# Output-projection norm sums moved to the vector engine, a dedicated last value block, and a re-split and reordered output tail

A Trainium2 kernel in raw Bass, reviewed for correctness before it was run.

## The reference

~~~python
import math
import jax, jax.numpy as jnp
from jax import lax
import numpy as np
D_MODEL = 2048
BATCH = 1
SEQ = 256
DEPTH = 1
N_META = 16
BLOCK_Q = 128
ROPE_THETA = 500000.0
EPS = 1e-6
N_DIFF_HEADS = 8
DIFF_HEAD_DIM = 64
DIFF_V_DIM = 2 * DIFF_HEAD_DIM
DIFF_ROT_DIM = DIFF_HEAD_DIM // 4
N_FOX_HEADS = 8
FOX_HEAD_DIM = 128
N_BRANCH = 2
DIFF_QK_W = N_DIFF_HEADS * 2 * DIFF_HEAD_DIM
DIFF_V_W = N_DIFF_HEADS * DIFF_V_DIM
FOX_W = N_FOX_HEADS * FOX_HEAD_DIM
W_IN_SPLITS = (DIFF_QK_W, DIFF_QK_W, DIFF_V_W, FOX_W, FOX_W, FOX_W, N_FOX_HEADS, D_MODEL, D_MODEL)
W_IN_COLS = sum(W_IN_SPLITS)
PEER_HEADS = 8
PEER_N_KEYS = 128
PEER_N_EXPERTS = PEER_N_KEYS * PEER_N_KEYS
PEER_KEY_DIM = 128
PEER_HALF = PEER_KEY_DIM // 2
PEER_TOPK = 16
PEER_CHUNK = 128
kernel_name = 'hybrid_diff_fox_peer_meta'
def rms_norm(x, g):
    x32 = x.astype(jnp.float32)
    y = x32 * lax.rsqrt(jnp.mean(x32 * x32, axis=-1, keepdims=True) + EPS)
    return (y * g.astype(jnp.float32)).astype(x.dtype)
def rope_tables(length, rot_dim):
    inv = ROPE_THETA ** (-jnp.arange(0, rot_dim, 2, dtype=jnp.float32) / rot_dim)
    ang = jnp.arange(length, dtype=jnp.float32)[:, None] * inv[None, :]
    return jnp.cos(ang), jnp.sin(ang)
def partial_rope(x, cos, sin):
    half = cos.shape[-1]
    r = 2 * half
    shape = (1, cos.shape[0]) + (1,) * (x.ndim - 3) + (half,)
    c, s = cos.reshape(shape), sin.reshape(shape)
    xr = x[..., :r].astype(jnp.float32)
    x1, x2 = xr[..., :half], xr[..., half:]
    rot = jnp.concatenate([x1 * c - x2 * s, x2 * c + x1 * s], axis=-1).astype(x.dtype)
    return jnp.concatenate([rot, x[..., r:]], axis=-1)
def block_ranges(length):
    n_blocks = (length - N_META) // BLOCK_Q
    return [(0, N_META)] + [(N_META + i * BLOCK_Q, N_META + (i + 1) * BLOCK_Q) for i in range(n_blocks)]
def causal_mask(lo, hi):
    qpos = jnp.arange(lo, hi)
    kpos = jnp.arange(hi)
    return kpos[None, :] <= qpos[:, None]
def diff_attention(q1, q2, k1, k2, v, lam):
    scale = DIFF_HEAD_DIM ** -0.5
    outs = []
    for lo, hi in block_ranges(q1.shape[1]):
        mask = causal_mask(lo, hi)
        def probs(q, k):
            s = jnp.einsum('bqhd,bkhd->bhqk', q[:, lo:hi], k[:, :hi]).astype(jnp.float32) * scale
            return jax.nn.softmax(jnp.where(mask, s, -jnp.inf), axis=-1)
        p = probs(q1, k1) - lam * probs(q2, k2)
        outs.append(jnp.einsum('bhqk,bkhd->bqhd', p.astype(v.dtype), v[:, :hi]))
    return jnp.concatenate(outs, axis=1)
def forgetting_attention(q, k, v, cum_logf):
    scale = FOX_HEAD_DIM ** -0.5
    outs = []
    for lo, hi in block_ranges(q.shape[1]):
        mask = causal_mask(lo, hi)
        s = jnp.einsum('bqhd,bkhd->bhqk', q[:, lo:hi], k[:, :hi]).astype(jnp.float32) * scale
        s = s + cum_logf[:, :, lo:hi, None] - cum_logf[:, :, None, :hi]
        p = jax.nn.softmax(jnp.where(mask, s, -jnp.inf), axis=-1)
        outs.append(jnp.einsum('bhqk,bkhd->bqhd', p.astype(v.dtype), v[:, :hi]))
    return jnp.concatenate(outs, axis=1)
def split_cols(y, sizes):
    points, acc = [], 0
    for sz in sizes[:-1]:
        acc += sz
        points.append(acc)
    return jnp.split(y, points, axis=-1)
def peer(h, w_query, sub_keys, expert_u, expert_v):
    b, length, d = h.shape
    t = h.reshape(b * length, d)
    n_tok = t.shape[0]
    q = (t @ w_query).reshape(n_tok, PEER_HEADS, 2, PEER_HALF)
    s = jnp.einsum('thcd,hcnd->thcn', q, sub_keys).astype(jnp.float32)
    v1, i1 = lax.top_k(s[:, :, 0], PEER_TOPK)
    v2, i2 = lax.top_k(s[:, :, 1], PEER_TOPK)
    cand = (v1[..., :, None] + v2[..., None, :]).reshape(n_tok, PEER_HEADS, PEER_TOPK * PEER_TOPK)
    best, j = lax.top_k(cand, PEER_TOPK)
    e_idx = (jnp.take_along_axis(i1, j // PEER_TOPK, axis=-1) * PEER_N_KEYS
             + jnp.take_along_axis(i2, j % PEER_TOPK, axis=-1))
    gate = jax.nn.softmax(best, axis=-1)
    pad = (-n_tok) % PEER_CHUNK
    tp = jnp.pad(t, ((0, pad), (0, 0))).reshape(-1, PEER_CHUNK, d)
    ep = jnp.pad(e_idx, ((0, pad), (0, 0), (0, 0))).reshape(-1, PEER_CHUNK, PEER_HEADS, PEER_TOPK)
    gp = jnp.pad(gate, ((0, pad), (0, 0), (0, 0))).reshape(-1, PEER_CHUNK, PEER_HEADS, PEER_TOPK)
    def chunk(args):
        tc, ec, gc = args
        u_sel = expert_u[ec]
        a = jax.nn.gelu(jnp.einsum('cd,chkd->chk', tc, u_sel).astype(jnp.float32), approximate=False)
        w = (gc * a).astype(tc.dtype)
        return jnp.einsum('chk,chkd->cd', w, expert_v[ec])
    out = lax.map(chunk, (tp, ep, gp))
    return out.reshape(-1, d)[:n_tok].reshape(b, length, d)
def setup_inputs(seed: int = 0) -> dict:
    key = jax.random.key(seed)
    ks = jax.random.split(key, 24)
    f32 = jnp.float32
    nrm = lambda k, shape, sc: jax.random.normal(k, shape, f32) * sc
    L_ = DEPTH
    return {
        'x': nrm(ks[0], (BATCH, SEQ, D_MODEL), 1.0),
        'meta_tokens': nrm(ks[1], (N_META, D_MODEL), 1.0),
        'norm_mix_g': 1.0 + nrm(ks[2], (L_, D_MODEL), 0.02),
        'w_in': nrm(ks[3], (L_, D_MODEL, W_IN_COLS), D_MODEL ** -0.5),
        'b_forget': 2.0 + nrm(ks[4], (L_, N_FOX_HEADS), 0.5),
        'b_gate': nrm(ks[5], (L_, N_BRANCH, D_MODEL), 0.02),
        'diff_q_norm_g': 1.0 + nrm(ks[6], (L_, DIFF_HEAD_DIM), 0.02),
        'diff_k_norm_g': 1.0 + nrm(ks[7], (L_, DIFF_HEAD_DIM), 0.02),
        'fox_q_norm_g': 1.0 + nrm(ks[8], (L_, FOX_HEAD_DIM), 0.02),
        'fox_k_norm_g': 1.0 + nrm(ks[9], (L_, FOX_HEAD_DIM), 0.02),
        'lambda_q1': nrm(ks[10], (L_, DIFF_HEAD_DIM), 0.1),
        'lambda_k1': nrm(ks[11], (L_, DIFF_HEAD_DIM), 0.1),
        'lambda_q2': nrm(ks[12], (L_, DIFF_HEAD_DIM), 0.1),
        'lambda_k2': nrm(ks[13], (L_, DIFF_HEAD_DIM), 0.1),
        'diff_subln_g': 1.0 + nrm(ks[14], (L_, DIFF_V_DIM), 0.02),
        'w_branch_diff': nrm(ks[15], (L_, DIFF_V_W, D_MODEL), DIFF_V_W ** -0.5),
        'w_branch_fox': nrm(ks[16], (L_, FOX_W, D_MODEL), FOX_W ** -0.5),
        'w_out': nrm(ks[17], (L_, D_MODEL, D_MODEL), D_MODEL ** -0.5),
        'norm_peer_g': 1.0 + nrm(ks[18], (L_, D_MODEL), 0.02),
        'peer_w_query': nrm(ks[19], (L_, D_MODEL, PEER_HEADS * PEER_KEY_DIM), D_MODEL ** -0.5),
        'peer_sub_keys': nrm(ks[20], (L_, PEER_HEADS, 2, PEER_N_KEYS, PEER_HALF), PEER_HALF ** -0.5),
        'peer_expert_u': nrm(ks[21], (L_, PEER_N_EXPERTS, D_MODEL), D_MODEL ** -0.5),
        'peer_expert_v': nrm(ks[22], (L_, PEER_N_EXPERTS, D_MODEL), PEER_HEADS ** -0.5),
    }
def reference(x, meta_tokens, norm_mix_g, w_in, b_forget, b_gate, diff_q_norm_g, diff_k_norm_g,
              fox_q_norm_g, fox_k_norm_g, lambda_q1, lambda_k1, lambda_q2, lambda_k2, diff_subln_g,
              w_branch_diff, w_branch_fox, w_out, norm_peer_g, peer_w_query, peer_sub_keys,
              peer_expert_u, peer_expert_v):
    b = x.shape[0]
    meta = jnp.broadcast_to(meta_tokens.astype(x.dtype)[None], (b, N_META, D_MODEL))
    h_res = jnp.concatenate([meta, x], axis=1)
    length = h_res.shape[1]
    cos, sin = rope_tables(length, DIFF_ROT_DIM)
    for l in range(DEPTH):
        h = rms_norm(h_res, norm_mix_g[l])
        dq, dk, dv, fq, fk, fv, f_logit, g_a, g_b = split_cols(h @ w_in[l], W_IN_SPLITS)
        dq = partial_rope(rms_norm(dq.reshape(b, length, N_DIFF_HEADS, 2, DIFF_HEAD_DIM), diff_q_norm_g[l]), cos, sin)
        dk = partial_rope(rms_norm(dk.reshape(b, length, N_DIFF_HEADS, 2, DIFF_HEAD_DIM), diff_k_norm_g[l]), cos, sin)
        dv = dv.reshape(b, length, N_DIFF_HEADS, DIFF_V_DIM)
        lam_init = 0.8 - 0.6 * math.exp(-0.3 * l)
        lam = (jnp.exp(jnp.sum(lambda_q1[l].astype(jnp.float32) * lambda_k1[l].astype(jnp.float32)))
               - jnp.exp(jnp.sum(lambda_q2[l].astype(jnp.float32) * lambda_k2[l].astype(jnp.float32)))
               + lam_init)
        o_diff = diff_attention(dq[..., 0, :], dq[..., 1, :], dk[..., 0, :], dk[..., 1, :], dv, lam)
        o_diff = rms_norm(o_diff, diff_subln_g[l]) * (1.0 - lam_init)
        y_diff = o_diff.reshape(b, length, DIFF_V_W) @ w_branch_diff[l]
        fq = rms_norm(fq.reshape(b, length, N_FOX_HEADS, FOX_HEAD_DIM), fox_q_norm_g[l])
        fk = rms_norm(fk.reshape(b, length, N_FOX_HEADS, FOX_HEAD_DIM), fox_k_norm_g[l])
        fv = fv.reshape(b, length, N_FOX_HEADS, FOX_HEAD_DIM)
        log_f = jax.nn.log_sigmoid((f_logit + b_forget[l]).astype(jnp.float32))
        cum_logf = jnp.transpose(jnp.cumsum(log_f, axis=1), (0, 2, 1))
        o_fox = forgetting_attention(fq, fk, fv, cum_logf)
        y_fox = o_fox.reshape(b, length, FOX_W) @ w_branch_fox[l]
        merged = jax.nn.sigmoid(g_a + b_gate[l, 0]) * y_diff + jax.nn.sigmoid(g_b + b_gate[l, 1]) * y_fox
        h_res = h_res + merged @ w_out[l]
        h2 = rms_norm(h_res, norm_peer_g[l])
        h_res = h_res + peer(h2, peer_w_query[l], peer_sub_keys[l], peer_expert_u[l], peer_expert_v[l])
    return h_res[:, N_META:]
_drawn_inputs = setup_inputs
def setup_inputs(seed=0):
    import zlib
    import numpy as np
    out = dict(_drawn_inputs(seed))
    spreads = {}
    factors = {'b_gate': 5.61,
     'diff_q_norm_g': 3.004,
     'diff_k_norm_g': 3.153,
     'fox_q_norm_g': 17.527,
     'fox_k_norm_g': 18.597,
     'lambda_q1': 6.328,
     'diff_subln_g': 9.302,
     'norm_peer_g': 11.389}
    for name, (base, spread) in spreads.items():
        noise = np.random.default_rng([zlib.crc32(name.encode()), seed]).standard_normal(out[name].shape)
        drawn = base * np.exp(spread * noise) if base else spread * noise
        out[name] = __import__('jax').numpy.asarray(drawn.astype(out[name].dtype))
    for name, factor in factors.items():
        out[name] = (out[name] * factor).astype(out[name].dtype)
    return out
~~~

## The kernel before

This version passed the check below.

Parts that the change does not touch are left out, as marked.

~~~python
import numpy as np
from contextlib import ExitStack
import concourse.bass as bass
from concourse import mybir
F32 = mybir.dt.float32
F32R = mybir.dt.float32r
U32 = mybir.dt.uint32
BF16 = mybir.dt.bfloat16
ACT = mybir.ActivationFunctionType
ALU = mybir.AluOpType
AX = mybir.AxisListType
ds = bass.ds
P = 128
D = 2048
KC = D // P
META = 16
T = 256
L = META + T
HEADS = 8
PER_HEAD = 10
NK = 128
TOPK = 16
NSEL = HEADS * TOPK
TD = 192
TS = T - TD
NS = TOPK // 2
ROWS = HEADS * NS
RING = 3
EPS = 1e-6
LAM_INIT = 0.2
HALF = 1024
NEG = -1e30
LOWEST = -3.0e38
B_W_IN = HEADS * PER_HEAD
B_BRANCH, B_OUT, B_QUERY, B_U, B_V = KC, KC, HEADS, NK, NK
F_BRANCH = B_W_IN
F_OUT = F_BRANCH + B_BRANCH
F_QUERY = F_OUT + B_OUT
F_U = F_QUERY + B_QUERY
F_V = F_U + B_U
BLOCKS = F_V + B_V
PIECES = [(0, 2), (2, 4), (4, 8), (8, 12), (12, 16)]
STARTS = {a: n for n, (a, b) in enumerate(PIECES)}
QK_AT = {"dq": (0, T), "dk": (T, L), "fq": (T + L, T), "fk": (2 * T + L, L)}
QK_W = 2 * (T + L)
PAIRS = (0, 2, 6, 7, 8, 9)
KEYS = (META + P, META + 2 * P)
SC_W = sum(KEYS)
CONSTS = [("mean2048", P), ("eps", 1), ("rope_cos", T + L), ("rope_sin", T + L), ("mask", SC_W), ("mean64", P),
          ("mean128", P), ("ident", P), ("one", 1), ("rows01", 3),
          ("iota16", TOPK), ("token", 2), ("coef", 4)]
FIRST_CONSTS = P + 1
PARAMS = [("g_mix", KC), ("g_peer", KC), ("b_gate", 2 * KC), ("g_dq", 1), ("g_dk", 1), ("g_fq", 1), ("g_fk", 1),
# ... lines 54 to 114 left out
def hybrid_layer(nc, stream, u_cols, u_rows, v_rows, x_t, params, consts, h1_rows, gates_at, out):
    with ExitStack() as ctx:
        def sb(name, cols, dt=F32):
            return ctx.enter_context(nc.sbuf_tensor(name, [P, cols], dt))
        def sem(name):
            return ctx.enter_context(nc.semaphore(name))
# ... lines 121 to 126 left out
        psum = ctx.enter_context(nc.psum_tensor("psum", [P, 8 * 512], F32))
# ... lines 128 to 143 left out
        MID = NK * T // 2
# ... lines 145 to 156 left out
        C = {n: c_sb[:, a:a + w] for n, (a, w) in c_at.items()}
# ... lines 158 to 237 left out
        W = arena[:, 0:NK * TD].rearrange("p (c t) -> p c t", c=NK)
# ... lines 239 to 246 left out
        W_AT = (2 * KC * T, 0)
# ... lines 248 to 252 left out
        TURN = 15
        ROUTES = 2 * HEADS
        LO_SPLIT = B_U - 24
        BEFORE = 12
# ... lines 257 to 274 left out
        ROUTE_STEPS = {m: [(t, k) for t in range(ROUTES) for k in range(8) if route_at(t, k) == m]
                       for m in range(-BEFORE, 2 * B_U)}
        GATE_STEPS = {route_at(t, 7) + 3: t for t in range(ROUTES)}
        ROW_STEPS = {row_at(n): n for n in range(2 * ROWS)}
        assert len(ROW_STEPS) == 2 * ROWS
        h1_low, h1_high, res, low_rows = arena[:, D:2 * D], arena[:, 2 * D:3 * D], got[0], got[1]
        U_BANKS = (0, 1, 2, 3)
        def score_bank(h, c):
            return bank(2 + c, h % 2 * 2 * NK, 2 * NK)
        def f(ap):
            return ap.bitcast(F32)
        block_landed = [sem(f"block_landed{s}") for s in range(3)]
        landed = [sem(f"half_landed{s}") for s in range(4)]
        hi_done, lo_done, half_done = sem("hi_done"), sem("lo_done"), sem("half_multiplied")
        bank_free = sem("bank_free")
        low_copied, low_added = sem("x_lo_half_copied"), sem("x_lo_half_added")
        loaded, x_loaded = sem("constants_loaded"), [sem(f"x_loaded{n}") for n in range(4)]
        first_loaded, params_loaded, sums_done = sem("first_constants_loaded"), sem("params_loaded"), sem("sums_done")
        wf_split, wf_rest = sem("forget_weights_hi"), sem("forget_weights_lo")
        sq_done, ms_done, std_done = sem("squares_done"), sem("mean_square_done"), sem("std_done")
        h2_weighted = sem("h2_weighted")
        normed, split_hi, split_lo = sem("normed"), sem("x_hi_done"), sem("x_lo_done")
        forget_ps, forget_z, forget_e = sem("forget_logits"), sem("forget_z"), sem("forget_ln")
        forget_abs, cum_done, cum_moved, lam_dots, lam_exp = (
            sem("forget_abs"), sem("cum_done"), sem("cum_moved"), sem("lambda_dots"), sem("lambda_exp"))
        dve_s, act_s = sem("vector_chain"), sem("scalar_chain")
        head_ms, head_std, head_normed = sem("head_mean_square"), sem("head_std"), sem("head_normed")
        rot_done, roped = sem("rope_swapped"), sem("roped")
        cum_fixed, scored, masked, exped = sem("cum_rows_fixed"), sem("scored"), sem("masked"), sem("exponentials")
        prob_ready, vt_done, v_ready = sem("probabilities"), sem("v_transposed"), sem("v_ready")
        pt_done, pt_ready, pv_done, o_ready = sem("p_transposed"), sem("p_ready"), sem("pv_done"), sem("heads_out")
        sig_done, key_scores, scores_sb = sem("sigmoids"), sem("head_key_scores"), sem("head_scores_in_sbuf")
        rows_ps, rows_act, rows_out = sem("h1_rows_psum"), sem("h1_rows_in_sbuf"), sem("h1_rows_stored")
        sc_ready, sc_taken, best_ready, best_exp = (
            sem("head_scores_ready"), sem("head_scores_taken"), sem("head_best_ready"), sem("head_best_exp"))
        padding_set = sem("padding_set")
        zero_set, zeroed, picked = sem("zeros_set"), sem("gates_zeroed"), [sem(f"picks_ready{b}") for b in range(2)]
        moved = [sem(f"picks_moved{n}") for n in range(2)]
        x_rows_ps, x_doubled = sem("sparse_rows_psum"), sem("sparse_tokens_doubled")
        row_in, row_used = [sem(f"expert_rows_in{n}") for n in range(RING)], sem("expert_rows_used")
        low_part = sem("x_lo_products")
        dots_act, acc_zero = sem("sparse_gelu"), sem("accumulator_zeroed")
        acc_in, acc_moved, sparse_out, low_sb, low_products = (
            sem("accumulator_in"), sem("accumulator_moved"), sem("sparse_rows_summed"), sem("low_rows_in_sbuf"),
            sem("low_rows_multiplied"))
        res_sb = sem("high_rows_in_sbuf")
        scattered = [sem(f"gates_scattered{b}") for b in range(2)]
        first_gates = [sem(f"first_gates_in{n}") for n in range(2)]
        gates_in, scaled = [sem(f"gates_in{n}") for n in range(2)], sem("weights_gated")
        o_ms, o_std_done, heads_normed = sem("head_out_mean_square"), sem("head_out_std"), sem("head_out_normed")
        w_hi, w_lo = sem("expert_weight_hi"), sem("expert_weight_lo")
        rows_back = [sem(f"h1_rows_back{n}") for n in range(2)]
        out_sb, stored = sem("out_in_sbuf"), sem("stored")
        block = ctx.enter_context(nc.Block())
        def hi_half(act, base, k):
            s = k % 4
            act.wait_ge(landed[s], base * 4 + 16 * (k // 4 + 1))
            nc.scalar.activation(whi[:, s * HALF:(s + 1) * HALF], raw[:, s * HALF:(s + 1) * HALF],
                                 ACT.Copy).then_inc(hi_done, 1)
        def lo_half(dve, base, k):
            s = k % 4
            dve.wait_ge(hi_done, base + k + 1)
            nc.vector.tensor_tensor(wlo[:, k % 2 * HALF:(k % 2 + 1) * HALF], raw[:, s * HALF:(s + 1) * HALF],
                                    f(whi[:, s * HALF:(s + 1) * HALF]), ALU.subtract).then_inc(lo_done, 1)
        def hi_block(act, b):
            act.wait_ge(block_landed[b % 3], 16 * (b // 3 + (b % 3 == 2)))
            nc.scalar.activation(whi[:, b % 2 * D:(b % 2 + 1) * D], slots[b % 3], ACT.Copy).then_inc(hi_done, 2)
        def lo_block(dve, b):
            dve.wait_ge(hi_done, 2 * F_U + 2 * b + 2)
            dve.wait_ge(half_done, 2 * F_U + 2 * b - 2)
            halves = [t.rearrange("p (z n) -> p z n", z=2) for t in (slots[b % 3], f(whi[:, b % 2 * D:(b % 2 + 1) * D]))]
            if LO_SPLIT <= b < B_U:
                for z in range(2):
                    nc.vector.tensor_tensor(lows[b % 2][:, z], *(t[:, z] for t in halves), ALU.subtract).then_inc(lo_done, 1)
            else:
                nc.vector.tensor_tensor(lows[b % 2], *halves, ALU.subtract).then_inc(lo_done, 2)
        @block.sync
        def _(sp):
# ... lines 353 to 366 left out
            with sp.Fori(0, F_U // 2 - 1) as i:
                for s in range(4):
                    sp.wait_ge(lo_done, i * 4 + (s + 1))
                    load(i * 4 + (4 + s), s)
            def load_block(b):
# ... lines 372 to 375 left out
            def move_picks(h):
# ... lines 377 to 380 left out
                for dst, side in ((dense, 0), (sparse, 1)):
                    for j in range(2):
                        sp.dma_start(dst[j * TS:(j + 1) * TS, :, at],
                                     mixed[h][side * TS:(side + 1) * TS, :, j * NS:(j + 1) * NS]).then_inc(moved[h % 2], 16)
            for s in range(4):
                n = 2 * F_U - 4 + s
                sp.wait_ge(lo_done, n + 1)
                load(n + 4, s)
                if s == 2:
# ... lines 390 to 392 left out
            for n in range(B_U + B_V - 3):
                sp.wait_ge(lo_done, 2 * F_U + 2 * n + 2)
                load_block(n + 3)
                for h in range(HEADS):
# ... lines 397 to 399 left out
                if c == 1:
                    sp.wait_ge(row_used, ROWS)
                    sp.dma_start(acc[TS:P, :], h1_rows[TS:P, D:2 * D]).then_inc(acc_in, 16)
                if c == B_V - 6:
                    sp.wait_ge(row_used, 2 * ROWS)
                    sp.dma_start(res[TS:P, :], acc[0:TS, :]).then_inc(acc_moved, 16)
                if c % 2 == 0 and 0 <= c < B_V - 4:
                    sp.wait_ge(scaled, c + 2)
                    load_gates(c // 2 + 2)
            sp.dma_start(h1_high[0:TS, :], h1_rows[0:TS, D:2 * D]).then_inc(rows_back[1], 16)
            sp.dma_start(h1_low, h1_rows[:, 0:D]).then_inc(rows_back[0], 16)
            sp.wait_ge(sparse_out, 1)
            sp.dma_start(out[TD:T, :], res[TS:P, :]).then_inc(stored, 16)
            for n in range(4):
                sp.wait_ge(out_sb, n + 1)
                sp.dma_start(out[0:P, n * 512:(n + 1) * 512], arena[:, n * 512:(n + 1) * 512]).then_inc(stored, 16)
            for n in range(2):
                sp.wait_ge(out_sb, 5 + n)
                sp.dma_start(out[P:TD, n * HALF:(n + 1) * HALF],
                             res[0:TS, n * HALF:(n + 1) * HALF]).then_inc(stored, 16)
            sp.wait_ge(stored, 16 * 7)
            sp.wait_ge(rows_out, 16)
        @block.tensor
        def _(pe):
            mm = nc.tensor.matmul
            def mul_half(base, k, acc, hi, lo, start, stop, split={}):
                s = k % 4
                pe.wait_ge(hi_done, base + k + 1)
                for c in range(8):
                    if c in split:
                        pe.wait_ge(split_lo, split[c])
                    w = whi[:, s * HALF + c * P:s * HALF + (c + 1) * P]
                    mm(acc, w, hi[c], start=start and c == 0, stop=False)
                    mm(acc, w, lo[c], start=False, stop=False)
                pe.wait_ge(lo_done, base + k + 1)
                s = k % 2
                for c in range(8):
                    last = mm(acc, wlo[:, s * HALF + c * P:s * HALF + (c + 1) * P], hi[c],
                              start=False, stop=stop and c == 7)
                last.then_inc(half_done, 1)
            def pair_half(base, k, b, both, hi, start, stop, split={}):
                s = k % 4
                pe.wait_ge(hi_done, base + k + 1)
                for c in range(8):
                    if c in split:
                        pe.wait_ge(split_lo, split[c])
                    mm(bank(b), whi[:, s * HALF + c * P:s * HALF + (c + 1) * P], both[c], start=start and c == 0, stop=False)
                pe.wait_ge(lo_done, base + k + 1)
                s = k % 2
                for c in range(8):
                    last = mm(bank(b, 0, T), wlo[:, s * HALF + c * P:s * HALF + (c + 1) * P], hi[c],
                              start=False, stop=stop and c == 7)
                last.then_inc(half_done, 1)
            def pair_block(base, k, b_free, b, both, hi, split=None):
                pe.wait_ge(bank_free, b_free)
                first, second = {}, {}
                if split is not None:
# ... lines 457 to 460 left out
            def mul_block(base, k, b_free, acc, hi, lo, split=None):
                pe.wait_ge(bank_free, b_free)
                first, second = {}, {}
                if split is not None:
# ... lines 465 to 484 left out
            with pe.Fori(0, HEADS) as i:
# ... lines 486 to 491 left out
                for p in range(PER_HEAD):
# ... lines 493 to 522 left out
                    if p in (5, 6):
                        j, b = p - 5, (7, 5)[p - 5]
                        pe.wait_ge(bank_free, i * PER_HEAD + p + 2)
                        nc.tensor.transpose(psum[0:META, b * 512:b * 512 + P], vT[j][:, 0:META], C["ident"])
                        for n in range(2):
# ... lines 528 to 544 left out
                    if p in (8, 9):
# ... lines 546 to 549 left out
                        if j:
                            mm(bank(7, 0, T), C["mean128"], o_sq, start=True, stop=True).then_inc(o_ms, 1)
                        mm(bank(2, j * T, T), v[j][:, 0:P], pT[j][:, 0:T], start=True, stop=False)
                        mm(bank(2, j * T, T), v[j][:, P:2 * P], pT[j][:, T:2 * T], start=False, stop=False)
                        mm(bank(2, j * T + P, P), v[j][:, 2 * P:3 * P], pT[j][:, 2 * T:2 * T + P],
                           start=False, stop=True).then_inc(pv_done, 1)
            hi, both = [yhi[:, k, :] for k in range(KC)], [y_both[:, k] for k in range(KC)]
            def branch_block(i, q, split):
                pe.wait_ge(bank_free, i * 2 + (F_BRANCH + q + 1))
                base = i * 4 + 2 * F_BRANCH
                pair_half(base, 2 * q, 2 + q % 2, both[0:8], hi[0:8], True, True, split[0])
                pair_half(base, 2 * q + 1, q % 2, both[8:16], hi[8:16], True, True, split[1])
            branch_block(0, 0, ({0: 6, 2: 7, 4: 8}, {0: 9, 4: 10}))
            branch_block(0, 1, ({}, {}))
            with pe.Fori(0, B_BRANCH // 2 - 1) as i:
                for q in range(2, 4):
                    branch_block(i, q, ({}, {}))
            def h1_square(k, n, start, stop):
                pe.wait_ge(sq_done, n)
                return mm(bank(7, 0, T), C["mean2048"], h2_sq[:, ds(k, 1), :].rearrange("p a t -> p (a t)"),
                          start=start, stop=stop, skip_group_check=True)
            for q in range(2):
                pair_block(2 * F_OUT, 2 * q, F_OUT + q + 1, q, both, hi, None if q else 10)
            h1_square(0, 5, True, False)
            with pe.Fori(0, B_OUT // 2 - 1) as i:
                for q in range(2, 4):
                    pair_block(i * 4 + 2 * F_OUT, 2 * q, i * 2 + (F_OUT + q + 1), q - 2, both, hi)
                    h1_square(i * 2 + (q - 1), i * 2 + (q + 4), False, False)
            h1_square(KC - 1, KC + 4, False, True).then_inc(ms_done, 1)
            def h1_to_rows(b, at, first, end):
                for k in range(first, end):
                    last = nc.tensor.transpose(bank(at, (k - first) * P, P), h1T[:, k, b * P:(b + 1) * P], C["ident"])
                last.then_inc(rows_ps, 1)
            pe.wait_ge(bank_free, 2 + F_QUERY)
            h1_to_rows(1, 0, KC // 2, KC)
            h1_to_rows(0, 2, 0, KC)
            pe.wait_ge(std_done, 2)
            h1_to_rows(1, 6, 0, KC // 2)
            pe.wait_ge(rows_act, 1)
            hi, both = [zhi[:, k] for k in range(KC)], [z_all[:, :, k] for k in range(KC)]
            def head_scores(h):
                pe.wait_ge(bank_free, 2 + F_QUERY + h + 1)
                if h:
                    pe.wait_ge(scores_sb, h)
# ... lines 594 to 612 left out
            def expert_block(base, b, q):
# ... lines 614 to 616 left out
                else:
                    pe.wait_ge(bank_free, base + b + 1 - (2 if b > 3 else 0))
                pe.wait_ge(hi_done, base * 2 + 2 * b + 2)
                for c in range(KC):
                    mm(bank(at, 0, 2 * TD), hi_w[:, c * P:(c + 1) * P], z_all[:, :, c, 0:TD // TS, :], start=c == 0, stop=False)
                pe.wait_ge(lo_done, base * 2 + 2 * b + 1)
                for c in range(KC):
                    if c == KC // 2:
                        pe.wait_ge(lo_done, base * 2 + 2 * b + 2)
                    last = mm(bank(at, 0, TD), low(q, c), zhi[:, c, 0:TD // TS, :], start=False, stop=c == KC - 1)
                last.then_inc(half_done, 2)
            for b in range(4):
                expert_block(F_U, b, b)
                if b == 0:
                    head_scores(HEADS - 1)
            with pe.Fori(0, B_U // 4 - 1) as i:
                for q in range(4):
                    expert_block(i * 4 + F_U, 4 + q, q)
            def value_block(base, c, first, last_one=False):
                q = c % 2
                hi_w = whi[:, q * D:(q + 1) * D]
                def part(b, j, at, weights, low_part, begin, end):
                    for n in range(2):
                        src = lows[q][:, j, n * 512:(n + 1) * 512] if low_part else hi_w[:, (2 * j + n) * 512:(2 * j + n + 1) * 512]
                        last = mm(at[:, (b * 4 + j * 2 + n) * 512:(b * 4 + j * 2 + n + 1) * 512], weights, src,
                                  start=begin, stop=end, skip_group_check=True)
                    return last
                pe.wait_ge(w_hi, base + c + 1)
                pe.wait_ge(hi_done, base * 2 + 2 * F_V + 2 * c + 2)
                if first:
                    pe.wait_ge(bank_free, F_V)
                part(0, 0, psum, Whi[q][:, 0:P], False, first, False)
                if first:
                    pe.wait_ge(bank_free, 2 + F_V)
                part(0, 1, psum, Whi[q][:, 0:P], False, first, False)
                pe.wait_ge(w_lo, base + c + 1)
                if first:
                    pe.wait_ge(row_used, ROWS)
                for j in range(2):
                    part(0, j, psum, Wlo[q][:, 0:P], False, False, False)
                    part(1, j, psum, Wboth[q], False, first, False)
                pe.wait_ge(lo_done, base * 2 + 2 * F_V + 2 * c + 2)
                for j in range(2):
                    last = part(1, j, psum[0:TS, :], Whi[q][:, P:TD], True, False, True)
                    if last_one:
                        last.then_inc(low_products, 1)
                for j in range(2):
                    part(0, j, psum, Whi[q][:, 0:P], True, False, True).then_inc(half_done, 1)
            value_block(0, 0, True)
            value_block(0, 1, False)
            with pe.Fori(0, B_V // 2 - 2) as i:
                for q in range(2):
                    value_block(i * 2, 2 + q, False)
            value_block(0, B_V - 2, False)
            value_block(0, B_V - 1, False, True)
        @block.scalar
        def _(act):
            A = nc.scalar.activation
            ch = Chain(act, act_s)
            eps = C["eps"]
            for k in range(0, KC, 4):
                act.wait_ge(x_loaded[k // 4], 16)
                A(hn[:, k:k + 4, :], xT[:, k:k + 4, :], ACT.Square).then_inc(sq_done, 1)
            hi_half(act, 0, 0)
            act.wait_ge(first_loaded, 16)
            A(scal[:, 8:9], C["eps"], ACT.Sqrt)
            act.wait_ge(ms_done, 1)
            A(rstd0, bank(7, 0, L), ACT.Sqrt, bias=eps).then_inc(std_done, 1)
            act.wait_ge(params_loaded, 16)
            A(wf_hi, C["w_forget"], ACT.Copy).then_inc(wf_split, 1)
            hi_half(act, 0, 1)
            act.nop().then_inc(bank_free, 2)
            act.nop().then_inc(o_ready, 1)
            for a, b in PIECES:
# ... lines 691 to 695 left out
            hi_half(act, 0, 3)
            A(z8, psum[0:HEADS, 6 * 512:6 * 512 + L], ACT.Identity, bias=C["b_forget"][0:HEADS, :]).then_inc(forget_z, 1)
            act.wait_ge(lam_dots, 1)
            A(scal[:, 4:6], scal[:, 2:4], ACT.Exp).then_inc(lam_exp, 1)
# ... lines 700 to 703 left out
            with act.Fori(0, HEADS) as i:
                names = ["dq", "dk", "fq", "fk"]
                for p in range(PER_HEAD):
                    if p == 9:
                        act.wait_ge(half_done, i * 20 + 2 * p + 1)
                        hi_half(act, i * 20, 2 * p + 4)
                        A(sm[:, 18:19], C["eps"], ACT.Sqrt)
                    act.wait_ge(half_done, i * 20 + 2 * p + 2)
                    if p in (0, 2):
                        at, n = QK_AT[names[p]]
                        A(qk_raw[:, at:at + n], bank(p % 2, T, T), ACT.Copy).then_inc(low_copied, 1)
                    elif p < 4:
                        at, n = QK_AT[names[p]]
                        A(qk_raw[:, at:at + n], bank(p % 2, 0, n), ACT.Copy)
                        A(qk_sq[:, at:at + n], bank(p % 2, 0, n), ACT.Square).then_inc(bank_free, 1)
                    elif p < 6:
                        A(vT[p - 4], bank(p % 2, 0, L), ACT.Copy).then_inc(bank_free, 1)
                    else:
                        g = i * 4 + (p - 6)
# ... lines 723 to 910 left out
        def _(pool):
# ... lines 912 to 920 left out
            for h in range(HEADS):
                pool.wait_ge(o_ready, 2 * h + 1)
                pool.dma_start(blank[:, h * width:(h + 1) * width].rearrange("p (a n) -> p a n", n=P),
                               spread(zeros.unsqueeze(1), 1, width // P)).then_inc(zeroed, 16)
            pool.wait_ge(zeroed, 16 * HEADS)
            every = gates_at.rearrange("p c t -> (p c t)").unsqueeze(1)
            def gather(n):
                s = row_buffer(n)
                if n >= RING:
                    pool.wait_ge(row_used, n - (RING if n <= ROWS else 2) + 1)
                h, table = n % ROWS, (u_rows, v_rows)[n // ROWS]
                pool.indirect_dma_start(got[s], None, table,
                                        bass.IndirectOffsetOnAxis(sparse_row[:, h:h + 1].bitcast(U32), 0)
                                        ).then_inc(row_in[s], 16)
            def scatter(b, at, gate):
                pool.indirect_dma_start(every, bass.IndirectOffsetOnAxis(at.bitcast(U32), 0), gate, None,
                                        compute_op=ALU.add).then_inc(scattered[b], 16)
            def scatter_first(h, k):
                if k == 0:
                    pool.wait_ge(picked[0], h + 1)
                    if h:
                        pool.wait_ge(scattered[0], 16 * TOPK * h)
                scatter(0, pick_at[h][:, k:k + 1], pick_gate[h][:, k:k + 1])
            def scatter_rest(h, k):
                if k == 0:
                    pool.wait_ge(moved[h % 2], 64 * (h // 2 + 1))
                    if h:
                        pool.wait_ge(scattered[1], 16 * NS * h)
                n = h * NS + k
                scatter(1, dense_at[:, n:n + 1], dense_gate[:, n:n + 1])
            pool.wait_ge(rows_out, 16)
            for m in range(-BEFORE, 2 * B_U):
                for n in range(ROWS):
                    if m == gather_at(n):
                        if n % NS == 0:
                            pool.wait_ge(moved[n // NS % 2], 64 * (n // NS // 2 + 1))
                        gather(n)
                for n in range(ROWS + NSEL):
                    if m == scatter_at(n):
                        h, k = divmod(n, NS + TOPK)
                        if k < NS:
                            scatter_rest(h, k)
                        else:
                            scatter_first(h, k - NS)
            pool.wait_ge(scattered[0], 16 * NSEL)
            pool.wait_ge(scattered[1], 16 * ROWS)
            for p in range(2):
                pool.dma_start(gate_in[p], gates_at[:, 2 * p:2 * p + 2, :].rearrange("p c t -> p (c t)")
                               ).then_inc(first_gates[p], 16)
            for n in range(ROWS, 2 * ROWS):
                gather(n)
        @block.vector
        def _(dve):
            V = nc.vector
            ch = Chain(dve, dve_s)
            for n in range(4):
                dve.wait_ge(sq_done, n + 1)
                V.tensor_reduce(sums[n], hn[:, 4 * n:4 * n + 4, :].rearrange("p k t -> p t k"), AX.X,
                                ALU.add).then_inc(sums_done, 1)
            lo_half(dve, 0, 0)
            dve.wait_ge(std_done, 1)
            ch.link(V.reciprocal(rstd0, rstd0))
            def x_lo(n):
                a, b = PIECES[n]
# ... lines 985 to 987 left out
            for n, (a, b) in enumerate(PIECES):
                for k in range(a, b):
                    V.scalar_tensor_tensor(hn[:, k, :], xT[:, k, :], C["g_mix"][:, k:k + 1], rstd0, ALU.mult,
                                           ALU.mult).then_inc(normed, 1)
                if n:
                    x_lo(n - 1)
# ... lines 994 to 1019 left out
            ch.link(V.tensor_tensor(z, z, l_, ALU.subtract))
            V.tensor_tensor_scan(e_, C["one"][0:HEADS, :].broadcast_to([HEADS, L]), z, 0.0, ALU.mult, ALU.add).then_inc(cum_done, 1)
            dve.wait_ge(padding_set, 1)
            with dve.Fori(0, HEADS) as i:
# ... lines 1024 to 1117 left out
            def merge_product(i, q, j):
                dve.wait_ge(half_done, i * 4 + (2 * F_BRANCH + 2 * q + j + 1))
                if j == 0:
                    lo_half(dve, i * 4 + 2 * F_BRANCH, 2 * q + 2)
                    dve.wait_ge(sig_done, i * 2 + q + 1)
                    dve.wait_ge(bank_free, i * 2 + (F_BRANCH + q + 2))
                g = gates[:, ds(i * 2 + q + KC * (1 - j), 1), :].rearrange("p a t -> p (a t)")
                dve.wait_ge(low_copied, i * 4 + (HEADS * len(PAIRS) + 2 * q + j + 1))
                ch.link(V.tensor_tensor(br[j], bank(2 * (1 - j) + q, 0, T), br[j], ALU.add))
                ch.link(V.tensor_tensor(br[j], br[j], g, ALU.mult))
            def merge_sum(i, q):
                V.tensor_tensor(merged[:, ds(i * 2 + q, 1), :].rearrange("p a t -> p (a t)"), br[0], br[1],
                                ALU.add).then_inc(bank_free, 1)
            last = B_BRANCH // 2 - 1
            with dve.Fori(0, last) as i:
# ... lines 1133 to 1139 left out
            merge_product(last, 0, 0)
            merge_product(last, 0, 1)
            merge_sum(last, 0)
            lo_half(dve, last * 4 + 2 * F_BRANCH, 3)
            merge_product(last, 1, 0)
            for n, (a, b) in enumerate(PIECES):
                if a == HEADS:
                    merge_product(last, 1, 1)
                    merge_sum(last, 1)
                    dve.wait_ge(bank_free, 2 + F_OUT)
                piece_lo(merged[:, a:b, :], n, 10)
            lo_half(dve, last * 4 + 2 * F_BRANCH, 5)
            with dve.Fori(0, B_OUT // 2) as i:
                ch.enter(i, 2)
                for q in range(2):
                    for j in range(2):
                        dve.wait_ge(half_done, i * 4 + (2 * F_OUT + 2 * q + j + 1))
                        if j:
                            at = h1T[:, ds(i * 2 + q, 1), :].rearrange("p a t -> p (a t)")
                            ch.link(V.tensor_tensor(at, bank(q, T, T),
                                                    xT[:, ds(i * 2 + q, 1), META:L].rearrange("p a t -> p (a t)"), ALU.add))
                            V.tensor_tensor(at, bank(q, 0, T), at, ALU.add).then_inc(bank_free, 1)
                        lo_half(dve, i * 4 + 2 * F_OUT, 2 * q + j + 2)
                        if j:
                            dve.wait_ge(bank_free, i * 2 + (F_OUT + q + 3))
                            V.tensor_scalar(h2[:, ds(i * 2 + q, 1), :].rearrange("p a t -> p (a t)"), at,
                                            C["g_peer"][:, ds(i * 2 + q, 1)], None, ALU.mult).then_inc(h2_weighted, 1)
                ch.leave(B_OUT // 2)
            def h2_lo(n):
                a, b = PIECES[n]
                dve.wait_ge(split_hi, 15 + n + 1)
                V.tensor_tensor(zlo[:, a:b], h2[:, a:b, :].rearrange("p k (g t) -> p k g t", t=TS), f(zhi[:, a:b]),
                                ALU.subtract).then_inc(split_lo, 1)
            dve.wait_ge(bank_free, 2 + F_QUERY)
            dve.wait_ge(std_done, 2)
            ch.link(V.reciprocal(rstd2, rstd2))
            for n, (a, b) in enumerate(PIECES):
                dve.wait_ge(h2_weighted, b)
                V.tensor_tensor(h2[:, a:b, :], h2[:, a:b, :], spread(rstd2.unsqueeze(1), 1, b - a),
                                ALU.mult).then_inc(normed, b - a)
                if n:
                    h2_lo(n - 1)
# ... lines 1182 to 1262 left out
            for k in range(2 * B_QUERY):
                dve.wait_ge(half_done, 2 * F_QUERY + k + 1)
                lo_half(dve, 2 * F_QUERY, k + 2)
                if k % 2:
                    q = k // 2
                    dve.wait_ge(low_copied, HEADS * len(PAIRS) + 2 * B_BRANCH + q + 1)
                    V.tensor_tensor(qT[:, q, :], bank(q % 2, 0, T), qT[:, q, :], ALU.add).then_inc(bank_free, 1)
                step(k - 2 * B_QUERY)
            def gate_weights(chunk):
# ... lines 1272 to 1274 left out
                else:
                    dve.wait_ge(gates_in[n], 16 * (chunk // 4))
                V.tensor_tensor(W[:, chunk, :], W[:, chunk, :], gate_in[n][:, q * TD:(q + 1) * TD], ALU.mult).then_inc(scaled, 1)
            def weight_lo(chunk):
                q = chunk % 2
                dve.wait_ge(w_hi, chunk + 1)
                V.tensor_tensor(Wlo[q], W[:, chunk, :], f(Whi[q]), ALU.subtract).then_inc(w_lo, 1)
            def expert_sum(n):
                dve.wait_ge(half_done, 2 * F_U + 2 * n + 2)
                dve.wait_ge(low_part, n + 1)
                V.tensor_tensor(W[:, n, :], bank(U_BANKS[n % 4], 0, TD), W[:, n, :], ALU.add).then_inc(bank_free, 1)
            for n in range(B_U):
                if n:
# ... lines 1288 to 1298 left out
            for c in range(B_V):
# ... lines 1300 to 1306 left out
                    lo_block(dve, n + 1)
                if c == B_V - 4:
                    dve.wait_ge(acc_moved, 16)
                    V.tensor_tensor(res[TS:P, :], res[TS:P, :], acc[TS:P, :], ALU.add).then_inc(sparse_out, 1)
            dve.wait_ge(rows_back[1], 16)
            for j in range(2):
                half = slice(j * HALF, (j + 1) * HALF)
                dve.wait_ge(low_products, j + 1)
                V.tensor_tensor(res[0:TS, half], psum[0:TS, 2048 + j * HALF:2048 + (j + 1) * HALF], h1_high[0:TS, half],
                                ALU.add).then_inc(res_sb, 1)
            for n in range(4):
                dve.wait_ge(rows_back[0], 16)
                dve.wait_ge(half_done, 2 * BLOCKS - 1 + n // 2)
                V.tensor_tensor(arena[:, n * 512:(n + 1) * 512], bank(n), h1_low[:, n * 512:(n + 1) * 512],
                                ALU.add).then_inc(out_sb, 1)
            for j in range(2):
                half = slice(j * HALF, (j + 1) * HALF)
                dve.wait_ge(low_sb, j + 1)
                dve.wait_ge(res_sb, j + 1)
                V.tensor_tensor(res[0:TS, half], res[0:TS, half], low_rows[0:TS, half], ALU.add).then_inc(out_sb, 1)
def lay_out(inputs):
    w_in = inputs["w_in"][0]
    n = HEADS * P
    cuts = np.cumsum([0, n, n, n, n, n, n, HEADS, D, D])
    dq, dk, dv, fq, fk, fv, wf, ga, gb = (w_in[:, a:b] for a, b in zip(cuts[:-1], cuts[1:]))
    gate_cols = np.concatenate([ga, gb], 1)
    half = np.r_[0:8, 16:40, 8:16, 40:64]
    turned = np.r_[half, 64 + half]
    dq, dk = (w.reshape(D, HEADS, P)[:, :, turned].reshape(D, n) for w in (dq, dk))
    order = []
    for h in range(HEADS):
        s = slice(h * P, (h + 1) * P)
# ... lines 1339 to 1359 left out
    put("g_dq", np.tile(inputs["diff_q_norm_g"][0][half], 2)[:, None])
    put("g_dk", np.tile(inputs["diff_k_norm_g"][0][half], 2)[:, None])
# ... lines 1362 to 1370 left out
def kernel(**inputs):
# ... lines 1372 to 1376 left out
    aps = {n: nc.dram_tensor(n, a.shape, F32, kind="ExternalInput").ap() for n, a in arrays.items()}
    h1_rows = nc.dram_tensor("h1_rows", (P, 2 * D), F32, kind="Internal").ap()
    gates_at = nc.dram_tensor("gates", (P, NK, TD), F32, kind="Internal").ap()
    out = nc.dram_tensor("out", (T, D), F32, kind="ExternalOutput").ap()
# ... lines 1381 to 1384 left out
~~~

## The change

The mean square of the post-attention residual no longer costs one ones-matmul per chunk. The vector engine adds the squared chunks into chunk 0 as they arrive, and the tensor engine does only two matmuls at the end. The last expert-value block is reordered so that its banks 4 to 7 finish first and its banks 0 to 3 finish one at a time, each signalling `last_products`, so evacuation and stores overlap the remaining matmuls. The final add for tokens 128 to 191 moves to GpSimd, and the stores are issued in the new order of readiness.

~~~diff
--- before.py
+++ after.py
@@ -291,9 +291,9 @@
         loaded, x_loaded = sem("constants_loaded"), [sem(f"x_loaded{n}") for n in range(4)]
         first_loaded, params_loaded, sums_done = sem("first_constants_loaded"), sem("params_loaded"), sem("sums_done")
         wf_split, wf_rest = sem("forget_weights_hi"), sem("forget_weights_lo")
         sq_done, ms_done, std_done = sem("squares_done"), sem("mean_square_done"), sem("std_done")
-        h2_weighted = sem("h2_weighted")
+        h2_weighted, h1_summed = sem("h2_weighted"), sem("h1_squares_summed")
         normed, split_hi, split_lo = sem("normed"), sem("x_hi_done"), sem("x_lo_done")
         forget_ps, forget_z, forget_e = sem("forget_logits"), sem("forget_z"), sem("forget_ln")
         forget_abs, cum_done, cum_moved, lam_dots, lam_exp = (
             sem("forget_abs"), sem("cum_done"), sem("cum_moved"), sem("lambda_dots"), sem("lambda_exp"))
@@ -316,9 +316,9 @@
         dots_act, acc_zero = sem("sparse_gelu"), sem("accumulator_zeroed")
         acc_in, acc_moved, sparse_out, low_sb, low_products = (
             sem("accumulator_in"), sem("accumulator_moved"), sem("sparse_rows_summed"), sem("low_rows_in_sbuf"),
             sem("low_rows_multiplied"))
-        res_sb = sem("high_rows_in_sbuf")
+        res_sb, res_out, last_products = sem("high_rows_in_sbuf"), sem("rows_summed"), sem("last_products")
         scattered = [sem(f"gates_scattered{b}") for b in range(2)]
         first_gates = [sem(f"first_gates_in{n}") for n in range(2)]
         gates_in, scaled = [sem(f"gates_in{n}") for n in range(2)], sem("weights_gated")
         o_ms, o_std_done, heads_normed = sem("head_out_mean_square"), sem("head_out_std"), sem("head_out_normed")
@@ -409,15 +409,18 @@
             sp.dma_start(h1_high[0:TS, :], h1_rows[0:TS, D:2 * D]).then_inc(rows_back[1], 16)
             sp.dma_start(h1_low, h1_rows[:, 0:D]).then_inc(rows_back[0], 16)
             sp.wait_ge(sparse_out, 1)
             sp.dma_start(out[TD:T, :], res[TS:P, :]).then_inc(stored, 16)
-            for n in range(4):
+            for n in range(2):
                 sp.wait_ge(out_sb, n + 1)
                 sp.dma_start(out[0:P, n * 512:(n + 1) * 512], arena[:, n * 512:(n + 1) * 512]).then_inc(stored, 16)
             for n in range(2):
-                sp.wait_ge(out_sb, 5 + n)
+                sp.wait_ge(res_out, n + 1)
                 sp.dma_start(out[P:TD, n * HALF:(n + 1) * HALF],
                              res[0:TS, n * HALF:(n + 1) * HALF]).then_inc(stored, 16)
+            for n in range(2, 4):
+                sp.wait_ge(out_sb, n + 1)
+                sp.dma_start(out[0:P, n * 512:(n + 1) * 512], arena[:, n * 512:(n + 1) * 512]).then_inc(stored, 16)
             sp.wait_ge(stored, 16 * 7)
             sp.wait_ge(rows_out, 16)
         @block.tensor
         def _(pe):
@@ -563,20 +566,17 @@
             branch_block(0, 1, ({}, {}))
             with pe.Fori(0, B_BRANCH // 2 - 1) as i:
                 for q in range(2, 4):
                     branch_block(i, q, ({}, {}))
-            def h1_square(k, n, start, stop):
-                pe.wait_ge(sq_done, n)
-                return mm(bank(7, 0, T), C["mean2048"], h2_sq[:, ds(k, 1), :].rearrange("p a t -> p (a t)"),
-                          start=start, stop=stop, skip_group_check=True)
             for q in range(2):
                 pair_block(2 * F_OUT, 2 * q, F_OUT + q + 1, q, both, hi, None if q else 10)
-            h1_square(0, 5, True, False)
             with pe.Fori(0, B_OUT // 2 - 1) as i:
                 for q in range(2, 4):
                     pair_block(i * 4 + 2 * F_OUT, 2 * q, i * 2 + (F_OUT + q + 1), q - 2, both, hi)
-                    h1_square(i * 2 + (q - 1), i * 2 + (q + 4), False, False)
-            h1_square(KC - 1, KC + 4, False, True).then_inc(ms_done, 1)
+            pe.wait_ge(h1_summed, 1)
+            mm(bank(7, 0, T), C["mean2048"], h2_sq[:, 0, :], start=True, stop=False)
+            pe.wait_ge(sq_done, 4 + KC)
+            mm(bank(7, 0, T), C["mean2048"], h2_sq[:, KC - 1, :], start=False, stop=True).then_inc(ms_done, 1)
             def h1_to_rows(b, at, first, end):
                 for k in range(first, end):
                     last = nc.tensor.transpose(bank(at, (k - first) * P, P), h1T[:, k, b * P:(b + 1) * P], C["ident"])
                 last.then_inc(rows_ps, 1)
@@ -631,9 +631,9 @@
                     head_scores(HEADS - 1)
             with pe.Fori(0, B_U // 4 - 1) as i:
                 for q in range(4):
                     expert_block(i * 4 + F_U, 4 + q, q)
-            def value_block(base, c, first, last_one=False):
+            def value_block(base, c, first):
                 q = c % 2
                 hi_w = whi[:, q * D:(q + 1) * D]
                 def part(b, j, at, weights, low_part, begin, end):
                     for n in range(2):
@@ -656,20 +656,38 @@
                     part(0, j, psum, Wlo[q][:, 0:P], False, False, False)
                     part(1, j, psum, Wboth[q], False, first, False)
                 pe.wait_ge(lo_done, base * 2 + 2 * F_V + 2 * c + 2)
                 for j in range(2):
-                    last = part(1, j, psum[0:TS, :], Whi[q][:, P:TD], True, False, True)
-                    if last_one:
-                        last.then_inc(low_products, 1)
+                    part(1, j, psum[0:TS, :], Whi[q][:, P:TD], True, False, True)
                 for j in range(2):
                     part(0, j, psum, Whi[q][:, 0:P], True, False, True).then_inc(half_done, 1)
             value_block(0, 0, True)
             value_block(0, 1, False)
             with pe.Fori(0, B_V // 2 - 2) as i:
                 for q in range(2):
                     value_block(i * 2, 2 + q, False)
             value_block(0, B_V - 2, False)
-            value_block(0, B_V - 1, False, True)
+            def last_value_block(c):
+                q = c % 2
+                hi_w = [whi[:, q * D + n * 512:q * D + (n + 1) * 512] for n in range(4)]
+                lo_w = [lows[q][:, n // 2, n % 2 * 512:(n % 2 + 1) * 512] for n in range(4)]
+                pe.wait_ge(w_hi, c + 1)
+                pe.wait_ge(hi_done, 2 * F_V + 2 * c + 2)
+                pe.wait_ge(w_lo, c + 1)
+                for n in range(4):
+                    mm(bank(4 + n), Wboth[q], hi_w[n], start=False, stop=False, skip_group_check=True)
+                pe.wait_ge(lo_done, 2 * F_V + 2 * c + 2)
+                for n in range(4):
+                    last = mm(psum[0:TS, (4 + n) * 512:(5 + n) * 512], Whi[q][:, P:TD], lo_w[n], start=False, stop=True,
+                              skip_group_check=True)
+                    if n % 2:
+                        last.then_inc(low_products, 1)
+                for n in range(4):
+                    mm(bank(n), Whi[q][:, 0:P], hi_w[n], start=False, stop=False, skip_group_check=True)
+                    mm(bank(n), Wlo[q][:, 0:P], hi_w[n], start=False, stop=False, skip_group_check=True)
+                    mm(bank(n), Whi[q][:, 0:P], lo_w[n], start=False, stop=True,
+                       skip_group_check=True).then_inc(last_products, 1)
+            last_value_block(B_V - 1)
         @block.scalar
         def _(act):
             A = nc.scalar.activation
             ch = Chain(act, act_s)
@@ -968,8 +986,13 @@
                 pool.dma_start(gate_in[p], gates_at[:, 2 * p:2 * p + 2, :].rearrange("p c t -> p (c t)")
                                ).then_inc(first_gates[p], 16)
             for n in range(ROWS, 2 * ROWS):
                 gather(n)
+            for j in range(2):
+                half = slice(j * HALF, (j + 1) * HALF)
+                pool.wait_ge(low_sb, j + 1)
+                pool.wait_ge(res_sb, j + 1)
+                nc.gpsimd.tensor_tensor(res[0:TS, half], res[0:TS, half], low_rows[0:TS, half], ALU.add).then_inc(res_out, 1)
         @block.vector
         def _(dve):
             V = nc.vector
             ch = Chain(dve, dve_s)
@@ -1148,24 +1171,25 @@
                     merge_sum(last, 1)
                     dve.wait_ge(bank_free, 2 + F_OUT)
                 piece_lo(merged[:, a:b, :], n, 10)
             lo_half(dve, last * 4 + 2 * F_BRANCH, 5)
-            with dve.Fori(0, B_OUT // 2) as i:
-                ch.enter(i, 2)
-                for q in range(2):
-                    for j in range(2):
-                        dve.wait_ge(half_done, i * 4 + (2 * F_OUT + 2 * q + j + 1))
-                        if j:
-                            at = h1T[:, ds(i * 2 + q, 1), :].rearrange("p a t -> p (a t)")
-                            ch.link(V.tensor_tensor(at, bank(q, T, T),
-                                                    xT[:, ds(i * 2 + q, 1), META:L].rearrange("p a t -> p (a t)"), ALU.add))
-                            V.tensor_tensor(at, bank(q, 0, T), at, ALU.add).then_inc(bank_free, 1)
-                        lo_half(dve, i * 4 + 2 * F_OUT, 2 * q + j + 2)
-                        if j:
-                            dve.wait_ge(bank_free, i * 2 + (F_OUT + q + 3))
-                            V.tensor_scalar(h2[:, ds(i * 2 + q, 1), :].rearrange("p a t -> p (a t)"), at,
-                                            C["g_peer"][:, ds(i * 2 + q, 1)], None, ALU.mult).then_inc(h2_weighted, 1)
-                ch.leave(B_OUT // 2)
+            for k in range(KC):
+                q = k % 2
+                dve.wait_ge(half_done, 2 * F_OUT + 2 * k + 1)
+                lo_half(dve, 2 * F_OUT, 2 * k + 2)
+                dve.wait_ge(half_done, 2 * F_OUT + 2 * k + 2)
+                ch.link(V.tensor_tensor(h1T[:, k, :], bank(q, T, T), xT[:, k, META:L], ALU.add))
+                V.tensor_tensor(h1T[:, k, :], bank(q, 0, T), h1T[:, k, :], ALU.add).then_inc(bank_free, 1)
+                lo_half(dve, 2 * F_OUT, 2 * k + 3)
+                dve.wait_ge(bank_free, F_OUT + k + 3)
+                V.tensor_scalar(h2[:, k, :], h1T[:, k, :], C["g_peer"][:, k:k + 1], None, ALU.mult).then_inc(h2_weighted, 1)
+                if k > 1:
+                    dve.wait_ge(sq_done, 4 + k)
+                    last = V.tensor_tensor(h2_sq[:, 0, :], h2_sq[:, 0, :], h2_sq[:, k - 1, :], ALU.add)
+                    if k < KC - 1:
+                        ch.link(last)
+                    else:
+                        last.then_inc(h1_summed, 1)
             def h2_lo(n):
                 a, b = PIECES[n]
                 dve.wait_ge(split_hi, 15 + n + 1)
                 V.tensor_tensor(zlo[:, a:b], h2[:, a:b, :].rearrange("p k (g t) -> p k g t", t=TS), f(zhi[:, a:b]),
@@ -1315,16 +1339,11 @@
                 V.tensor_tensor(res[0:TS, half], psum[0:TS, 2048 + j * HALF:2048 + (j + 1) * HALF], h1_high[0:TS, half],
                                 ALU.add).then_inc(res_sb, 1)
             for n in range(4):
                 dve.wait_ge(rows_back[0], 16)
-                dve.wait_ge(half_done, 2 * BLOCKS - 1 + n // 2)
+                dve.wait_ge(last_products, n + 1)
                 V.tensor_tensor(arena[:, n * 512:(n + 1) * 512], bank(n), h1_low[:, n * 512:(n + 1) * 512],
                                 ALU.add).then_inc(out_sb, 1)
-            for j in range(2):
-                half = slice(j * HALF, (j + 1) * HALF)
-                dve.wait_ge(low_sb, j + 1)
-                dve.wait_ge(res_sb, j + 1)
-                V.tensor_tensor(res[0:TS, half], res[0:TS, half], low_rows[0:TS, half], ALU.add).then_inc(out_sb, 1)
 def lay_out(inputs):
     w_in = inputs["w_in"][0]
     n = HEADS * P
     cuts = np.cumsum([0, n, n, n, n, n, n, HEADS, D, D])
~~~

## The check

The check is the build for the chip, then a run in the instruction-level simulator with its race detector on. The run must end, and the outputs must be finite and agree with the reference within bounds. The ways it can end:

A. it passes
B. a data race: two accesses to the same memory (SBUF, PSUM or DRAM) that nothing orders, a PSUM bank conflict among them
C. a semaphore race: a wait that different increments can meet, or an increment or clear that is not ordered with a wait and can change what the wait sees
D. deadlock or hang: instructions wait on each other for ever, whether the build finds the cycle, the simulator stops, or the run times out
E. NaN or inf turns up in an output or on the way
F. wrong values: finite, but they differ from the reference by more than the check allows
G. a read of memory that was never written or still holds another tile's data, or an access out of bounds
H. the build refuses the kernel: no space, an operand or instruction that the hardware rules do not allow, or a check of the builder such as low-precision accumulation
I. the chip stops the program with an error

## The review, before the run

**Square sums (`h2_sq`, `sq_done`, `h1_summed`).**
- The scalar engine writes the chunks. The old `h1_square(k, k + 5)` waits show that `sq_done` stands at 4 + k + 1 once chunk k is squared.
- The vector engine waits `sq_done >= 4 + k` and adds chunk k-1. At k=2 the wait is 6, which covers chunks 0 and 1. At k=15 it is 19, which covers chunk 14.
- Chunks 1 to 14 therefore go into chunk 0. The tensor engine adds chunk 0 after `h1_summed`, and chunk 15 after `sq_done >= 20`. All sixteen are counted once.
- Each in-place add is followed by `ch.link`, so the next add sees it. The last one increments `h1_summed`.
- `ms_done` still rises by one.

**Deadlock in that loop.** This is the place that deserves the least trust, because the scalar engine's loop is not shown.
- The vector engine waits for square k-1 only after all its own work for chunk k: `bank_free`, both `lo_half` calls and `h2_weighted`.
- The old tensor stream waited for the same square between `pair_block` k and k+1. That square therefore cannot depend on block k+1, nor on vector work for chunk k+1.
- The new edge is that the final mean matmul now follows `lo_half(2 * F_OUT, 33)`, which needs `hi_half` 33. The visible head loop runs `hi_half` four halves ahead (`2 * p + 4`). At that lead, half 33 belongs to chunk 14, before the square root that waits for `ms_done`.
- The load of half 33 needs only `lo_half` 29.

**Unrolled loop indices.** The old `i * 4 + 2q + j + 2` equals 2k+2 and 2k+3 with k = 2i+q, so raw slots and `wlo` parity match. `F_OUT + k + 3` equals 2 + F_OUT + (k+1), this chunk's own increment. Bank k%2 matches `pair_block`. The name `last` is rebound after its visible integer uses.

**Bank 7.** It is first written later than before, after a wait that transitively covers the scalar engine. The two matmuls are start/no-stop then no-start/stop with nothing between them, so dropping `skip_group_check` is harmless. The transposes into banks 6 and 7 still wait `std_done >= 2`.

**Last value block.**
- The waits have the old values with c=127, and `w_lo` still precedes `Wboth`.
- Banks 4 to 7 get `Wboth`·hi and then `Whi`·lo on rows 0 to 63. `low_products` rises after n=1 and n=3, so each count covers two finished banks, as before.
- Banks 0 to 3 get the same three products as before. All use `start=False`, so they accumulate on earlier blocks.
- `last_products` rises four times and the vector engine waits n+1. It reads bank n while the tensor engine writes bank n+1. The Trainium skill's "PSUM — Partial Sum Buffer" page makes bank × quadrant the collision unit, so this is clean.
- Scalar and vector reads of banks 4 to 7 follow the same `low_products` counts as before.

**`half_done` loses its last two increments.** It ends at 2·BLOCKS-2. The largest wait in `lo_block` is for b=255: 2·F_U+508 = 2·BLOCKS-4. Reuse of `whi` and `Whi` needs no more than block 126. The only visible waits above the new maximum were the replaced output waits.

**GpSimd add.** Both operands and the result are SBUF float32, 64 partitions from partition 0. It waits `low_sb` and `res_sb` at j+1, so both producers are ordered before it. The earlier gathers into these buffers are consumed before `acc_moved`, which the vector engine awaits before it reaches `res_sb`. The store of `res[TS:P, :]` touches other partitions.

**Stores.** There are 1 + 2 + 2 + 2 = 7, matching `16 * 7`. `out_sb` reaches 4 and is waited to 4; `res_out` reaches 2. Neither GpSimd nor the vector engine waits on a store, so the order cannot cycle.

**Budget and numerics.** About 107 named semaphores are used, of the 256 on the core, of which some are reserved. Fifteen float32 adds in place of PSUM accumulation change only rounding.

Chances: A 88%, B 3%, C 1%, D 4%, E 0.5%, F 1.5%, G 0.5%, H 1%, I 0.5%.
Forecast: A.

## The result

The version passed the check. It also gave the right result on a Trainium2 chip.

## Which parts matter

Each of these was run through the same check:

- the change without its part at lines 567 to 578 (from `def h1_square(k, n, start, stop):`) of the kernel before: passed the check
- the change without its part at lines 1152 to 1326 (from `with dve.Fori(0, B_OUT // 2) as i:`) of the kernel before: deadlocked ("DeadlockException: Deadlock detected! / simulate(): machine quiescent with 50 timeline(s) still parked — deadlock: /   core 0 I-1802: parked on DeviceAcquire { device: Engine { engine: PE, component: WAIT_STAGE }, role: OTHER, parts: DeviceParts { mask: 65535, mode: 0 } }")

## Why

The version passes because each moved piece of work got its own signal, and the counters that lost increments are not waited on above their new totals in the printed code.

**The square sums.** The scalar engine raises `sq_done` to 4 + k + 1 once chunk k is squared. The vector engine's `dve.wait_ge(sq_done, 4 + k)` therefore covers chunk k-1, which it then adds into `h2_sq[:, 0, :]`. Trips k = 2 to 15 add chunks 1 to 14. The tensor engine waits `h1_summed` and multiplies chunk 0, then waits `sq_done` at 4 + KC and multiplies chunk 15. All sixteen chunks enter the mean once. A wait of 3 + k would not by itself order the read of chunk k-1 after its write (not run).

**The handover to the tensor engine.** In tensor code order `pe.wait_ge(h1_summed, 1)` stands after all sixteen `pair_block` calls. The last `half_done` the vector loop needs is 2 * F_OUT + 32, which the sixteenth block has already raised. Placed before that block, the wait would close a cycle (not run).

The run that left out lines 1152 to 1326 agrees with the reading that the signal is needed. The vector engine then keeps the old loop, and nothing increments `h1_summed`. The tensor engine reaches that wait and nothing can meet it, which agrees with the message that names a PE wait stage. The message does not name the semaphore. Later in code order the restored tail would have hung as well: it waits `half_done` at 2 * BLOCKS - 1, or 751, and `half_done` now stops at 750.

**The run that kept the old tensor part.** With `h1_square` left in place it passed. The tensor engine reads chunk 0 before it issues the third block. The first vector add into chunk 0 waits for that block's `half_done`, so the read comes first. The old chain then sums unmodified chunks and the vector sums go unused. So the vector loop is harmless without the new consumer, while the new consumer needs the vector loop.

**The last value block.** Every matmul in it has `start=False`, so it accumulates on the 127 blocks before it. A `start=True` would discard their sums in the output it writes (not run). Each of banks 0 to 3 gets its three products in turn, and only the third increments `last_products`. The vector engine reads bank n at count n + 1, while the tensor engine is at bank n + 1 or later.

The largest printed wait on `half_done` outside the replaced ones is in `lo_block` at b = 255: 2 * 120 + 510 - 2 = 748, below 750.

**The GpSimd add and the stores.** The add waits `low_sb` and `res_sb` at j + 1, and the store waits `res_out` at n + 1. Seven stores meet `16 * 7`. In the printed code no engine waits for a store before producing what a later store needs, so no cycle through their order appears there.

**Not settled.** The scalar engine's loop and the body of `Chain` are left out above. That half 33 reaches the vector engine before the mean is needed, and that `ch.link` orders the in-place adds, rest on the pass. The tail was never run apart from the vector loop, and no run shows the gain in time.

## On a chip

The run on a Trainium2 chip gave the right result, so nothing stayed open for that run; one run does not show that no order depends on timing. The Trainium skill's page "VectorE: DVE Perf Modes" states that consecutive vector instructions do not make a read after a write safe on silicon, so the add that reads `h1T[:, k, :]` directly after its write leans on `ch.link`, whose body is not printed. Two in-place adds into chunk 0 are also linked, but they are not consecutive: five other vector instructions stand between them. Nothing shown measures whether the GpSimd add and the vector adds slow each other.

## The review in hindsight

The forecast of A was right. The deciding step was the comparison with the old tensor stream: it waited for square k-1 between blocks k and k+1, so the vector engine may wait for that square after its own chunk-k work without closing a cycle. That argument needs no line of the scalar engine's loop.

The count of `half_done` was the second step that mattered. The review saw that it ends two lower and checked that only the replaced output waits stood above it.

The review gave D the highest chance among the failures and named the square-sum loop as the place to trust least. The run with the vector part left out deadlocked, consistent with the handover in that loop: without the vector increment the tensor engine's wait is never met. The remaining doubt, half 33, was closed only by the lead of four halves seen in the head loop, and the review said so with "At that lead".

One count is off: the review speaks of fifteen float32 adds, but the vector loop makes fourteen, for chunks 1 to 14, and chunk 15 is still added in PSUM. The slip does not touch the forecast.

## What to carry to other kernels

When a sum moves from one engine to another, write down for each trip which chunk the wait covers, and check that the new consumer's wait stands after everything the producer needs from that engine. Move the signal and its wait together: here the wait on `h1_summed` without its increment deadlocked, while the increment without the wait passed. When a special last block stops incrementing a shared counter, compute the new total and compare it with every remaining wait.
